# A change to a kernel

A Trainium2 kernel in raw Bass. Each change is traced through the code before it is run; then its result is given, and at the end why.

## The inputs

From the reference program:

~~~python
D_MODEL = 1024
BATCH = 1
SEQ = 512
DEPTH = 2
GRID_W = 64
CTX_LEN = 256
N_MIXERS = 2
N_A_LAYERS = (DEPTH + 1) // 2
N_B_LAYERS = DEPTH // 2
CHUNK = 64
EPS = 1e-6
N_MOD = 6
A_HEADS = 8
A_DK = D_MODEL // 16
A_DV = D_MODEL // 8
A_PROJ = 2 * A_HEADS * A_DK + 2 * A_HEADS * A_DV + 4 * A_HEADS
CONV_W = 5
B_HEADS = 8
B_DK = D_MODEL // B_HEADS
B_DV = D_MODEL // B_HEADS
B_PROJ = 2 * B_HEADS * B_DK + 2 * B_HEADS * B_DV
ROPE_BASE = 10000.0
N_EXPERTS = 16
EXPERT_FF = D_MODEL
CAPACITY_FACTOR = 2
DEPTH_2 = 1
MIX_WIDTH = D_MODEL
DA_HEADS = 4
DA_QK_DIM = 64
DA_V_DIM = 2 * DA_QK_DIM
DA_WIDTH = DA_HEADS * DA_V_DIM
GLA_HEADS = 4
GLA_V_DIM = 64
GLA_K_DIM = GLA_V_DIM // 2
GLA_WIDTH = GLA_HEADS * GLA_V_DIM
GLA_GATE_RANK = 16
GLA_GATE_NORM = 16.0
GLA_CHUNK = 64
POOL_WINDOWS = (2, 4, 8, 16)
POOL_GROUPS = 4
POOL_WIDTH = MIX_WIDTH - DA_WIDTH - GLA_WIDTH
POOL_GROUP_DIM = POOL_WIDTH // POOL_GROUPS
DA_Q_COLS = DA_HEADS * 2 * DA_QK_DIM
DA_V_COLS = DA_WIDTH
def setup_inputs(seed=0):
    out = dict(first_inputs(seed))
    for name, value in second_inputs(seed + 1).items():
        if name != "x":
            out[name + "_2"] = value
    return out
def setup_inputs(seed=0):
    import zlib
    import numpy as np
    out = dict(_drawn_inputs(seed))
    spreads = {}
    factors = {'norm_mix_g': 4.553,
     'norm_ffn_g': 4.888,
     'mlstm_conv_b': 8.0,
     'mlstm_igate_b': 8.0,
     'mlstm_head_norm_g': 5.833,
     'ret_group_norm_g': 8.0,
     'lambda_vecs_2': 5.166,
     'gla_gate_b_2': 5.596}
    for name, (base, spread) in spreads.items():
        noise = np.random.default_rng([zlib.crc32(name.encode()), seed]).standard_normal(out[name].shape)
        drawn = base * np.exp(spread * noise) if base else spread * noise
        out[name] = jnp.asarray(drawn.astype(out[name].dtype))
    for name, factor in factors.items():
        out[name] = (out[name] * factor).astype(out[name].dtype)
    return out
~~~

## The kernel

This version passes the check below. Parts that the changes do not touch are left out, as marked.

~~~python
from contextlib import ExitStack
import numpy as np
import concourse.bass as bass
from concourse import mybir
F32 = mybir.dt.float32
U32 = mybir.dt.uint32
ACT = mybir.ActivationFunctionType
ALU = mybir.AluOpType
AX_X = mybir.AxisListType.X
P = 128
D = 1024
KT = D // P
LAT, CTX = 512, 256
TOK = LAT + CTX
LT, CT = LAT // P, CTX // P
TT = LT + CT
DEPTH = 2
N_MOD = 6
EPS = 1e-6
HEADS = 8
A_DK, DV = 64, 128
CONV_W = 5
EXPERTS = 16
CAP_LAT, CAP_CTX = 2 * LAT // EXPERTS, 2 * CTX // EXPERTS
GROUP = 32
CHUNK_COLS = 256
# ... lines 27 to 38 left out
    ("lambda_vecs", 256), ("eps", 1), ("quarter", 2), ("token", 4),
]
VEC_AT, VEC_N = {}, 0
for _name, _n in VECTORS:
    VEC_AT[_name] = VEC_N
# ... lines 44 to 50 stand in the diff
        self.nc, self.stage, self.by_name = nc, stage, {}
    def __getitem__(self, name):
        if name not in self.by_name:
            self.by_name[name] = Signals.spare.pop() if Signals.spare else self.nc.alloc_semaphore(f"{self.stage}_{name}")
        return self.by_name[name]
    def release(self):
        Signals.over.extend(self.by_name.values())
    @staticmethod
    def clear_beside(nc):
        numbers = [one.num for one in Signals.over]
        nc.clear_and_free_semaphores(list(Signals.over))
        Signals.spare.extend(Signals.cleared)
        Signals.rounds.append(len(numbers))
        Signals.cleared[:] = [nc.alloc_semaphore(f"spare_{len(Signals.rounds)}_{n}", num=n) for n in numbers]
        Signals.over.clear()
    @staticmethod
    def clear(nc):
        nc.clear_and_free_semaphores(Signals.over + Signals.cleared + Signals.spare)
# ... lines 69 to 74 left out
class Steps:
    def __init__(self, eng, sem, at=0):
        self.eng, self.sem, self.at = eng, sem, at
# ... lines 78 to 81 left out
class Kept:
    def __init__(self, nc, ctx):
        sb = lambda n, s: ctx.enter_context(nc.sbuf_tensor(n, s, F32))
        self.x = sb("x_feat", [P, KT, TOK])
        self.h = sb("h_feat", [P, KT, TOK])
        self.sumsq = sb("sumsq", [P, TOK])
        self.total = sb("total", [P, TT, 2])
        self.vec = sb("vec", [P, VEC_N, 1])
        self.mod = sb("mod", [P, DEPTH, 2, N_MOD * KT, 1])
        self.gain = sb("gain", [P, DEPTH, 2, 2, KT, 1])
        self.cond = sb("cond", [P, KT, 32])
        self.ident = sb("ident", [P, P])
        self.ones = sb("ones", [P, P])
        self.router = sb("router", [P, DEPTH, KT, EXPERTS])
        self.router_landed = nc.alloc_semaphore("router_landed")
# ... lines 97 to 101 left out
def square_sums(ctx, nc, K, name, parts, ready, sq=None, pairs=False, open_end=False):
    if sq is None:
        sq = ctx.enter_context(nc.sbuf_tensor(f"{name}_sq", [P, 2, TOK], F32))
    def squares(act, sig, c=None):
# ... lines 106 to 126 left out
class Feed:
    SLOTS = 4
    def __init__(self, nc, ctx, name, layers, slots=None):
        self.layers = layers
        self.first = [0]
        for w, _, _ in layers:
            self.first.append(self.first[-1] + w.shape[0])
        words = max(kt * cols for _, kt, cols in layers)
        self.slots = slots
        if slots is None:
            self.slots = ctx.enter_context(nc.sbuf_tensor(f"{name}_slots", [P, self.SLOTS, words], F32))
        self.sig = Signals(nc, name)
        self.landed = [self.sig[f"landed_{s}"] for s in range(self.SLOTS)]
        self.at = 0
        self.asked = 0
# ... lines 142 to 153 left out
    def fill(self, sp, free, limit=None, layer=None):
# ... lines 155 to 162 left out
    def wait(self, eng, c, layer=None):
# ... lines 164 to 167 left out
    def release(self):
        self.sig.release()
class Modulations:
    def __init__(self, nc, ctx, K, dram, sig, name, parts):
        sb = lambda n, s: ctx.enter_context(nc.sbuf_tensor(f"{name}_{n}", s, F32))
        pb = lambda n, s: ctx.enter_context(nc.psum_tensor(f"{name}_{n}", s, F32))
        self.K, self.dram, self.sig, self.parts = K, dram, sig, parts
        self.w = sb("ada_w", [P, KT, D])
        self.row = sb("ada_row", [P, D // 4])
        self.ps, self.ps_t = pb("ada_ps", [P, 512]), pb("ada_pst", [P, 512])
    def products(self, pe, n, landed):
        sig = self.sig
# ... lines 180 to 189 left out
    def evacuate(self, dve, n):
        dve.wait_ge(self.sig["ada_product"], n + 1)
        dve.tensor_copy(self.row[:], self.ps[:, 0:D // 4]).then_inc(self.sig["ada_row"], 1)
        self.finish(dve, n)
    def finish(self, dve, n):
        sig, K = self.sig, self.K
        layer, part = self.parts[n]
        dve.wait_ge(sig["ada_turned"], n + 1)
        turned = self.ps_t[:, 0:2 * P].rearrange("p (b c r) -> p c b r", b=2, c=4)
# ... lines 199 to 203 left out
        if part in (1, 4):
            ins.then_inc(sig["ada_scale"], 1)
            dve.wait_ge(sig["ada_scale"], sum(p in (1, 4) for _, p in self.parts[:n + 1]))
# ... lines 207 to 212 left out
class SideModulations(Modulations):
    PIECES = 4
    def __init__(self, nc, ctx, K, dram, sig, name, parts, room=None, rooms=None, row=None, bank=None):
        sb = lambda n, s: ctx.enter_context(nc.sbuf_tensor(f"{name}_{n}", s, F32))
        self.K, self.dram, self.sig, self.parts = K, dram, sig, parts
        self.rooms = rooms or [(sb("ada_w", [P, 2, D])[:] if room is None else room).rearrange("p q (c n) -> p q c n", c=4)]
        self.row = sb("ada_row", [P, D // 4]) if row is None else row
        if bank is None:
            bank = ctx.enter_context(nc.psum_tensor(f"{name}_ada_ps", [P, 512], F32))
        self.bank = bank
        self.ps, self.ps_t = bank[:, 0:256], bank[:, 256:512]
    def load(self, eng, m):
        r = m % len(self.rooms)
        if m >= len(self.rooms):
            eng.wait_ge(self.sig["ada_piece"], m - len(self.rooms) + 1)
        layer, part = self.parts[m // self.PIECES]
        p = m % self.PIECES
        eng.dma_start(self.rooms[r], self.dram["ada_w"][N_MOD * layer + part][:, 2 * p:2 * p + 2].rearrange("p q (c n) -> p q c n", c=4)
                      ).then_inc(self.sig[f"ada_landed_{r}"], 16)
    def piece(self, pe, m):
        sig = self.sig
# ... lines 234 to 238 left out
        for q in range(2):
            k = 2 * p + q
            for c in range(4):
                mm = pe.matmul(self.ps[32 * c:32 * c + 32, :], self.K.cond[:, k], self.rooms[r][:, q, c],
                               start=(k == 0), stop=(k == KT - 1), skip_group_check=True)
        mm.then_inc(sig["ada_piece"], 1)
    def turn(self, pe, n):
        pe.wait_ge(self.sig["ada_row"], n + 1)
        for b in range(2):
            mm = pe.transpose(self.ps_t[:, b * P:(b + 1) * P], self.row[:, b * P:(b + 1) * P], self.K.ident[:])
        mm.then_inc(self.sig["ada_turned"], 1)
    def keep_row(self, dve, n):
# ... lines 251 to 269 stand in the diff
            if m >= R:
                sp.wait_ge(self.sig["used"], m - R + 1)
            layer, part, n = self.tiles[m]
            sp.dma_start(self.rooms[m % R], self.dram["ada_t"][ROW_PARTS.index((layer, part)) * KT + n]
                         ).then_inc(self.sig[f"landed_{m % R}"], 16)
            self.asked += 1
    def load_behind(self, sp, where):
        if where in self.until:
            self.load_to(sp, self.until[where][1] + len(self.rooms))
    def silu(self, act):
        act.wait_ge(self.sig["cond"], 16 * len(self.conds))
        for cond in self.conds:
            ins = act.activation(cond, cond, ACT.Silu)
        ins.then_inc(self.sig["silu"], 1)
    def work(self, dve, where):
        K, sig = self.K, self.sig
        for m in range(*self.until.get(where, (0, 0))):
            layer, part, n = self.tiles[m]
            room = self.rooms[m % len(self.rooms)]
# ... lines 289 to 297 stand in the diff
                g = VEC_AT["norm_mix_g" if part == 1 else "norm_ffn_g"] + layer * KT
                for r in range(len(self.conds)):
                    dve.scalar_tensor_tensor(K.gain[:, layer, part // 3, r, :, 0], K.mod[:, layer, r, part * KT:(part + 1) * KT, 0],
                                             1.0, K.vec[:, g:g + KT, 0], ALU.add, ALU.mult)
class LateShift:
    CUTS = ((0, 4), (4, 6), (6, 8))
    def __init__(self, nc, K, dram, sixth, last):
        self.K, self.dram, self.sig, self.rooms = K, dram, Signals(nc, "late"), (sixth, last)
    def tile(self, k):
        return self.rooms[0][:, k] if k < 6 else self.rooms[1][:, k - 6]
    def load(self, eng):
        for n, (a, b) in enumerate(self.CUTS):
            room = self.rooms[0][:, a:b] if b <= 6 else self.rooms[1][:, a - 6:b - 6]
            eng.dma_start(room, self.dram["ada_w"][0][:, a:b]).then_inc(self.sig[f"landed_{n}"], 16)
    def borrow(self, row, bank):
        self.row, self.ps, self.ps_t = row, bank[:, 0:256], bank[:, 256:512]
    def tensor(self, pe):
        sig = self.sig
# ... lines 316 to 322 left out
        pe.wait_ge(sig["row"], 1)
        for b in range(2):
            mm = pe.transpose(self.ps_t[:, b * P:(b + 1) * P], self.row[:, b * P:(b + 1) * P], self.K.ident[:])
        mm.then_inc(sig["turned"], 1)
    def keep_row(self, dve):
        dve.wait_ge(self.sig["product"], 1)
        dve.tensor_copy(self.row[:], self.ps).then_inc(self.sig["row"], 1)
    def finish(self, dve):
        K = self.K
        dve.wait_ge(self.sig["turned"], 1)
        turned = self.ps_t.rearrange("p (b c r) -> p c b r", b=2, c=4)
# ... lines 334 to 337 left out
def first_stage(nc, K, dram, prefetch):
    sig = Signals(nc, "first")
    with ExitStack() as ctx:
        mods = Modulations(nc, ctx, K, dram, sig, "mod0", [(0, 1)])
        ps_q = ctx.enter_context(nc.psum_tensor("first_psq", [P, 1024], F32))
        ps_c = ctx.enter_context(nc.psum_tensor("first_psc", [P, 512], F32))
        root = K.total[:, 0:TT, 0]
        halves = ((0, KT // 2), (KT // 2, KT))
        with nc.Block() as block:
            @block.sync
            def _(sp):
# ... lines 349 to 352 left out
                for n, (a, b) in enumerate(halves):
                    sp.dma_start(mods.w[:, a:b], dram["ada_w"][1][:, a:b]).then_inc(sig[f"w_{n}"], 16)
# ... lines 355 to 357 left out
            def _(act):
# ... lines 359 to 362 left out
                ins.then_inc(sig["cond"], 1)
# ... lines 364 to 375 left out
            def _(pe):
# ... lines 377 to 388 left out
                pe.wait_ge(sig["cond"], 1)
                pe.wait_ge(sig["ident"], 16)
                mods.products(pe, 0, lambda k: pe.wait_ge(sig[f"w_{k // 4}"], 16) if k % 4 == 0 else None)
            @block.vector
            def _(dve):
                dve.memset(K.cond[:], 0.0).then_inc(sig["cleared"], 1)
# ... lines 395 to 399 left out
class Seven:
    FIRST, LATER, SPREAD = (1, 2, 5, 6, 7, 3, 4), (1, 6, 5, 7, 2, 3, 4), (1, 5, 2, 6, 7, 3, 4)
    def __init__(self, nc, ctx, K, dram, name, feed, rhs, sums, evacuate, make=True, by_token=False, mods=(), on_scalar=None,
# ... lines 403 to 406 left out
        self.before, self.weights_first = before, weights_first
# ... lines 408 to 412 left out
        self.nc, self.K, self.feed, self.rhs, self.sums, self.evacuate = nc, K, feed, rhs, sums, evacuate
        self.make, self.by_token, self.mods, self.on_scalar = make, by_token, mods, on_scalar
        self.after, self.beside, self.limit, self.norm, self.awake, self.late = after, beside or {}, limit, norm, awake, late
# ... lines 416 to 422 left out
        self.sig = Signals(nc, name)
# ... lines 424 to 439 left out
        self.ps = ps if ps is not None else ctx.enter_context(nc.psum_tensor(f"{name}_ps", [P, 7, 512], F32))
        self.side = SideModulations(nc, ctx, K, dram, self.sig, name, mods, **(side or {})) if mods else None
# ... lines 442 to 470 left out
        rows = slice(j * self.hk, (j + 1) * self.hk)
# ... lines 472 to 474 left out
    def bank(self, c, n):
# ... lines 476 to 497 left out
        sig, feed, beside, limit = self.sig, self.feed, self.beside, self.limit
# ... lines 499 to 519 left out
        sig, apart, K = self.sig, self.apart, self.K
# ... lines 521 to 586 left out
        sig, apart = self.sig, self.apart
# ... lines 588 to 610 left out
        sig, A = self.sig, self.A
# ... lines 612 to 623 left out
        sig, B = self.sig, lambda j, i: self.B(j, i, c)
# ... lines 625 to 635 left out
    def vector(self, dve):
        sig, B, norm, per = self.sig, self.B, self.norm, self.per
        first, fifth, U, V = self.first, self.fifth, self.U, self.V
        bank, made = self.bank, self.made
# ... lines 640 to 708 left out
    def release(self):
        self.feed.done()
        self.sig.release()
# ... lines 712 to 733 left out
    for S in stages:
# ... lines 735 to 740 left out
    for room, n, half in rooms:
# ... lines 742 to 761 left out
class Norm:
    def __init__(self, K, segments, gain, shift, given=False, late=None):
        self.K, self.segments, self.gain, self.shift, self.given, self.late = K, segments, gain, shift, given, late
        self.tiles = segments[-1][1] // P
    def begin(self, nc, ctx, sig, name, ps, columns):
        self.sig, self.ps, self.columns = sig, ps, columns
# ... lines 768 to 773 left out
        K, sig = self.K, self.sig
# ... lines 775 to 785 left out
        K, sig = self.K, self.sig
# ... lines 787 to 801 left out
        K, sig, n = self.K, self.sig, self.tiles
# ... lines 803 to 822 left out
class LateDouble:
    items = 3
    def __init__(self, K, rhs, sums, once, scale, mean, s, diag):
        self.K, self.rhs, self.sums, self.once, self.scale = K, rhs, sums, once, scale
        self.mean, self.s, self.diag = mean, s, diag
    def begin(self, nc, ctx, sig, name):
        self.sig = sig
        self.bank = ctx.enter_context(nc.psum_tensor(f"{name}_norm_ps", [P, 512], F32))
# ... lines 831 to 834 left out
    def vector_begin(self, dve, sig=None):
        K, sig = self.K, self.sig
# ... lines 837 to 851 left out
    begun = False
    def tensor(self, pe, c, p):
        sig = self.sig
# ... lines 855 to 875 left out
        K = self.K
# ... lines 877 to 883 left out
            pool.tensor_tensor(rows, rows, self.scale.unsqueeze(1).to_broadcast([P, 2, LAT]), ALU.mult).then_inc(sig["rows"], 1)
class LateNorm:
    SUMMED = KT - 2
    def __init__(self, K, gain, scale, root, diag, sq, ready):
        self.K, self.gain, self.scale, self.root, self.diag, self.sq, self.ready = K, gain, scale, root, diag, sq, ready
    def begin(self, nc, ctx, sig, name):
        self.sig = sig
        self.bank = ctx.enter_context(nc.psum_tensor(f"{name}_norm_ps", [P, 512], F32))
# ... lines 892 to 896 left out
        K, sig = self.K, self.sig
# ... lines 898 to 913 left out
        K, sig = self.K, self.sig
# ... lines 915 to 923 left out
        K, sig = self.K, self.sig
# ... lines 925 to 935 left out
    def __init__(self, nc, ff, late, last):
        self.ff, self.late, self.last = ff, late, last
        self.sig = Signals(nc, "gate")
# ... lines 939 to 943 left out
    def silu(self, act, c):
        act.wait_ge(self.sig["scaled"], c + 1)
        act.activation(self.rows(c), self.rows(c), ACT.Silu).then_inc(self.sig["silu"], 1)
# ... lines 947 to 972 left out
def modulated_norm(K, layer, part, segments, given=False, late=None):
    return Norm(K, segments, lambda r, k: K.gain[:, layer, part, r, k, :],
                lambda r, k: K.mod[:, layer, r, 3 * part * KT + k, :], given, late)
def sums_beside(ctx, nc, K, name, width, upto=KT):
# ... lines 977 to 980 left out
def add_gated(K, layer, part):
    def evacuate(dve, step, n, a, b, psum, extra):
        cuts = [a] + [LAT] * (a < LAT < b) + [b]
        for a0, b0 in zip(cuts, cuts[1:]):
            gate = K.mod[:, layer, int(a0 >= LAT), (3 * part + 2) * KT + n, :]
            xv = K.x[:, n, a0:b0]
            if extra is not None:
                step(dve.scalar_tensor_tensor(xv, extra[:, a0 - a:b0 - a], gate, xv, ALU.mult, ALU.add))
            ins = dve.scalar_tensor_tensor(xv, psum[:, a0 - a:b0 - a], gate, xv, ALU.mult, ALU.add)
        return ins
    return evacuate
# ... lines 992 to 1002 left out
COPIES = 4
GATE, UP, DOWN = 0, 1, 2
def route(nc, K, dram, layer, nt, streams, sorting, sorting_landed, ids, shift_rows, xs, xs_made, next_gather,
# ... lines 1006 to 1008 left out
    sig = Signals(nc, name)
    router = K.router[:, layer]
    with ExitStack() as ctx:
# ... lines 1012 to 1021 left out
        R = 2 * EXPERTS * COPIES
        G = nt // 2
# ... lines 1024 to 1028 left out
        turning = sb("work", [P, LAT])
        work = turning[0:R]
# ... lines 1031 to 1042 left out
        turned = [ps[:, 0:G * EXPERTS].rearrange("p (g e) -> p g e", e=EXPERTS) for ps in (ps_l, ps_c)]
# ... lines 1044 to 1244 left out
                    dve.tensor_scalar(ids["rows"][:, groups], turned[0][:, groups], 4.0, K.col("quarter", r), ALU.mult,
                                      ALU.add).then_inc(sig["ids"], 1)
                dve.tensor_copy(ids["place"][:, :, :, 0], turned[0])
                dve.wait_ge(sig["turned"], 2)
                dve.tensor_copy(ids["gates"][:, :, :, 0], turned[1])
# ... lines 1250 to 1258 left out
def words_of(room, *sizes):
    parts, at = [], 0
    for n in sizes:
        parts.append(room[:, at:at + n])
        at += n
    return parts
class Experts:
    BESIDE = (((), (0, 1, 2), (3, 4, 11), (5, 6, 12)), ((0, 1, 2, 3, 4, 5, 6, 7, 8, 9, 14, -1), (10,), (11,), (12,)))
    def __init__(self, nc, K, dram, layer, room, slots, late=0):
        self.layer, self.room, self.SLOTS, self.dram = layer, room, slots, dram
        self.sig = Signals(nc, f"moe{layer}")
        self.homes = [room[:, n * 2 * D:(n + 1) * 2 * D].rearrange("p (m d) -> p m d", m=2)
                      for n in range(min(slots, room.shape[1] // (2 * D)))]
        flat_h = K.h[:].rearrange("p k t -> p (k t)")
        self.guests = [flat_h[:, n * 2 * D:(n + 1) * 2 * D].rearrange("p (m d) -> p m d", m=2) for n in range(3)]
        if layer == 1:
            self.guests.append(K.x[:, :, LAT:TOK].rearrange("p (m q) c -> p m q c", m=2))
        self.AHEAD = slots + len(self.guests)
        self.in_h = range(slots, slots + 3)
        self.late = tuple(range(slots - late, slots))
        self.paired = min(slots, room.shape[1] // (2 * D))
        self.loads, self.landing = [0] * self.AHEAD, {}
        self.landed = [self.sig[f"w_landed_{s}"] for s in range(self.AHEAD)]
        order = [(0, GATE)]
        for e in range(EXPERTS):
            order.append((e, UP))
            if e + 1 < EXPERTS:
                order.append((e + 1, GATE))
            order.append((e, DOWN))
        self.first_chunk = {what: 4 * n for n, what in enumerate(order)}
        self.source = [e * 12 + 4 * part + c for e, part in order for c in range(4)]
# ... lines 1290 to 1297 left out
    def load(self, sp, n, count=1):
        source, at = self.source[n], self.slot(n)
        weights = self.dram[f"experts{self.layer}"]
        chunk = weights[source // 2, :, 2 * (source % 2):2 * (source % 2 + count)]
        to = self.home(n)
        if count == 2:
            to = self.room[:, at * 2 * D:(at + 2) * 2 * D].rearrange("p (m d) -> p m d", d=D)
        if len(to.shape) == 4:
            to, chunk = to.rearrange("p m q c -> p (m q) c"), chunk.rearrange("p m (q c) -> p (m q) c", q=4)
        sp.dma_start(to, chunk).then_inc(self.landed[at], 16)
        self.loads[at] += 1
        for i in range(count):
            self.landing[n + i] = (at, self.loads[at])
# ... lines 1311 to 1332 left out
def experts_stage(nc, K, dram, layer, segments, W, then=None, feed_next=None):
# ... lines 1334 to 1336 left out
    G = ns // GROUP
# ... lines 1338 to 1343 left out
    used_up = lambda e, part: first_chunk[e, part] + 4
    with ExitStack() as ctx:
        sb = lambda n, s, t=F32: ctx.enter_context(nc.sbuf_tensor(f"{name}_{n}", s, t))
        rows_id = sb("rows_id", [P, G, EXPERTS], U32)
        gates = sb("gates", [P, G, EXPERTS, 1])
# ... lines 1349 to 1351 left out
        sig = W.sig
        sorting = sb("sorting", [P, 2 + 3 * EXPERTS])
        rows = K.sumsq[:].rearrange("p (g n) -> p g n", g=G) if both else sb("rows", [P, G, QUARTER])[:]
# ... lines 1355 to 1364 left out
        with ExitStack() as sub:
            sbs = lambda n, s: sub.enter_context(nc.sbuf_tensor(f"{name}_{n}", s, F32))
# ... lines 1367 to 1389 left out
            def product(pe, e, part, chunks=range(4), groups=range(G)):
                for c in chunks:
# ... lines 1392 to 1396 left out
                    for m in range(2):
                        k = 2 * c + m
                        for g in groups:
                            turned = hid_t[:, g] if part == DOWN else xs[:, e % 2, g]
# ... lines 1401 to 1411 left out
            room = lambda u: (1, 3, 5, 6)[u % 4]
# ... lines 1413 to 1415 left out
            tiles = lambda r: streams[r][1] - streams[r][0]
            span = lambda u: tiles(units[u][0]) * P
            end_span = lambda u: tiles(at_end[u][0]) * P
            with nc.Block() as block:
# ... lines 1420 to 1646 left out
                def _(dve):
# ... lines 1648 to 1656 left out
                    def add_sum(k):
                        turned = block_turns[k % 2]
# ... lines 1659 to 1663 left out
                    def add_alone(e, batch):
# ... lines 1665 to 1667 left out
                        for u in batch:
                            dve.wait_ge(sig["alone_turned"], at + u + 1)
                            add(*units[u], room(u)).then_inc(sig["alone_summed"], 1)
# ... lines 1671 to 1673 left out
                    def turn_rows(e):
# ... lines 1675 to 1678 left out
                        if e >= 2:
                            dve.wait_ge(sig["w_used"], used_up(e - 2, UP))
# ... lines 1681 to 1704 left out
                    for e in range(EXPERTS):
# ... lines 1706 to 1713 left out
                        dve.wait_ge(sig["w_used"], used_up(e, UP))
                        dve.wait_ge(sig["silu"], e + 1)
# ... lines 1716 to 1729 left out
                        elif e < LATE:
                            dve.wait_ge(sig["w_used"], used_up(e, DOWN))
# ... lines 1732 to 1736 left out
                    if both:
                        for k in range(3, KT):
                            add_sum(k)
                        dve.wait_ge(sig["w_used"], used_up(LAST, DOWN))
# ... lines 1741 to 1743 left out
                    for u, (r, dt) in enumerate(at_end):
                        dve.wait_ge(sig["turned"], u + 1)
# ... lines 1746 to 1759 left out
    rows = slice(32 * d, 32 * d + HEADS)
# ... lines 1761 to 1763 left out
def mlstm_gates(nc, ctx, K, dram, w, landed, gate_rows, gate_tok, v, chunks):
    R = 32 + HEADS
# ... lines 1766 to 1770 left out
    ps = ctx.enter_context(nc.psum_tensor("gates_ps", [P, 1024], F32))
    ps_t = ctx.enter_context(nc.psum_tensor("gates_pst", [P, 2, 512], F32))
    shares = ps_t[:].rearrange("p b n -> p (b n)")
    adder = sb("adder", [P, P])
    turned = [ps_t[:, n, 0:m * TT * R].rearrange("p (u r) -> p u r", r=R) for n, m in ((0, 2), (1, 1))]
# ... lines 1776 to 1795 left out
    def turn(pe, sig):
        pe.wait_ge(sig["m_exp"], 1)
        for n, u, rows in ((0, 0, gate_rows[:, 0]), (0, 1, gate_rows[:, 2]), (1, 0, weights[:, 1])):
            for tt in range(TT):
                mm = pe.transpose(turned[n][:, u * TT + tt], rows[:, tt * P:(tt + 1) * P], K.ident[0:R, 0:R])
        mm.then_inc(sig["turned"], 1)
# ... lines 1802 to 1843 left out
        dve.sem_inc(sig["rows"], 1)
        dve.memset(v[:, :, :, DV], 1.0)
    def keep_turned(dve, sig):
        dve.wait_ge(sig["turned"], 1)
        dve.tensor_copy(gate_tok[:, 0:2 * TT], turned[0])
        dve.tensor_copy(gate_tok[:, 2 * TT:3 * TT], turned[1])
    def store(pool, sig):
        pool.wait_ge(sig["m_exp"], 1)
        for d in range(2):
            rows, to = slice(32 * d, 32 * d + HEADS), slice(d * HEADS, (d + 1) * HEADS)
            pool.dma_start(dram["top_scratch"][to], gate_rows[rows, 1]).then_inc(sig["stored"], 16)
# ... lines 1855 to 1857 left out
    def load(sp, sig):
        sp.wait_ge(sig["stored"], 96)
        for h in range(4):
            load_e(sp, dram, chunks, h)
        for i in range(2):
# ... lines 1863 to 1876 stand in the diff
    with ExitStack() as ctx:
# ... lines 1878 to 1889 stand in the diff
                    side.load(sp, m)
# ... lines 1891 to 1903 stand in the diff
                gates["store"](pool, sig)
            @block.tensor
            def _(pe):
                gates["logits"](pe, sig)
                for u in range(pairs):
# ... lines 1909 to 1912 left out
                    for i in range(2):
                        if (u, i) == (0, 1):
                            gates["add_shares"](pe, sig)
# ... lines 1916 to 1919 left out
                    if u in pieces:
                        side.piece(pe, pieces[u])
                    if u == TURN:
                        gates["turn"](pe, sig)
                    if u in turns:
                        side.turn(pe, turns[u])
# ... lines 1926 to 1931 stand in the diff
                    act.wait_ge(sig["pair_done"], u + 1)
                    act.activation(v[:, m:m + 2, 2 * c:2 * c + 2, 0:DV], product(u).rearrange("p m (h c) -> p m h c", h=2),
                                   ACT.Copy).then_inc(sig["psum_free"], 1)
                    if u == STABILISE:
                        gates["stabiliser"](act, sig)
                    if u in exps_of:
                        for d in range(2):
                            exps(act, chunks, gate_tok, exps_of[u], d, range(TT))
                    if u == SILU:
                        act.wait_ge(sig["conv"], 2 * (CONV_W + 1))
                        conv_silu(K, qk, act, KT // 2 - 1)
                        act.preload_act_table_set("natural_log_exp_and_others")
            @block.vector
            def _(dve):
# ... lines 1946 to 1960 stand in the diff
    for tap in range(CONV_W + 1):
        for i in range(2):
            n = 2 * c + i
            w = K.vec[:, VEC_AT["conv_w"] + min(tap, CONV_W - 1) * KT + n, :]
            src = qk[:, n, min(tap, CONV_W - 1):min(tap, CONV_W - 1) + WIDE]
            if tap == 0:
                dve.tensor_scalar(conv[:, i], src, w, None, ALU.mult).then_inc(sig["conv"], 1)
                continue
            dve.wait_ge(sig["conv"], before + 2 * tap - 1 + i)
            if tap < CONV_W - 1:
                dve.scalar_tensor_tensor(conv[:, i], src, w, conv[:, i], ALU.mult, ALU.add).then_inc(sig["conv"], 1)
                continue
            (a, b), off = (BOTH[0], 0) if tap == CONV_W - 1 else (BOTH[1], 2)
            dve.scalar_tensor_tensor(qk[:, n, a:b], src[:, a + off:b + off], w, conv[:, i, a + off:b + off],
                                     ALU.mult, ALU.add).then_inc(sig["conv"], 1)
# ... lines 1976 to 1983 left out
def add_mask(dve, chunks, h):
    sig = chunks["sig"]
# ... lines 1986 to 1988 left out
        ins = dve.tensor_tensor(e, e, chunks["mask"][:, d].unsqueeze(1).to_broadcast([P, TT, P]), ALU.add)
    ins.then_inc(sig["masked"], 1)
# ... lines 1991 to 1996 left out
def exps(act, chunks, gate_tok, h, d, tiles):
    sig, E = chunks["sig"], chunks["E"]
    act.wait_ge(sig["masked"], h + 1)
    for t in tiles:
        at = slice(t * P, (t + 1) * P)
        ins = act.activation(E[:, h % 4, d, at], E[:, h % 4, d, at], ACT.Exp, bias=gate_tok[:, t, 32 * d + h:32 * d + h + 1])
    if d == 1 and t == TT - 1:
        ins.then_inc(sig["exped"], 1)
def scale_q(dve, chunks, qk, p):
    sig, W = chunks["sig"], chunks["W"]
    dve.wait_ge(sig[f"w_{p % 2}"], 64 * (p // 2 + 1))
    for d in range(2):
        ins = dve.scalar_tensor_tensor(W[p % 2][:, d], W[p % 2][:, d], A_DK ** -0.5, qk[:, p, 0:TOK], ALU.mult, ALU.mult)
    ins.then_inc(sig["q_scaled"], 1)
def mlstm_attention(nc, K, dram, qk, v, o, gate_room, gate_tok, feed, o_slots, chunks, load_beside):
    sig, E, W, decay = (chunks[n] for n in ("sig", "E", "W", "decay"))
# ... lines 2013 to 2016 left out
    with ExitStack() as ctx:
        sb = lambda n, s: ctx.enter_context(nc.sbuf_tensor(f"mlstm_{n}", s, F32))
        room = feed.slots[:, 2:4].rearrange("p s n -> p (s n)")
# ... lines 2020 to 2026 left out
        ps = pb("ps", [P, 8, 512])
# ... lines 2028 to 2040 left out
        work = chunks["work"]
# ... lines 2042 to 2048 left out
            if (c, p) == (0, 2):
                gated(eng, HEADS)
                eng.wait_ge(sig["state"], STEPS * PAIRS)
                eng.wait_ge(sig["o_kept"], 2 * HEADS)
        squares, add_squares = square_sums(ctx, nc, K, "mout", [(k, 0, TOK) for k in range(KT - 2)],
# ... lines 2054 to 2063 stand in the diff
            s = 3 * (h % 2) + slot
            return [(h // 2 + 1, s)] if h // 2 + 1 < PAIRS and s < STEPS else []
        with nc.Block() as block:
            @block.sync
            def _(sp):
                for h in range(HEADS - 4):
# ... lines 2070 to 2073 left out
                    if h % 2 == 0:
                        c = h // 2 + 2
                        sp.wait_ge(sig["o_made"], 4 * (c - 1))
                        sp.dma_start(o_slots[c % 2], dram["mlstm_o"][c]).then_inc(sig[f"o_landed_{c % 2}"], 16)
# ... lines 2078 to 2086 left out
            def _(pe):
# ... lines 2088 to 2136 left out
                def outs(h, q):
# ... lines 2138 to 2147 left out
                    if q == 0:
                        pe.wait_ge(sig["q_scaled"], p + 1)
# ... lines 2150 to 2368 left out
MLSTM_ROOMS = (3 * TOK, KT * (TOK + 6), TT * HEADS * (DV + 1), KT * TOK, Feed.SLOTS * KT * CHUNK_COLS)
def mlstm_layer(nc, K, dram, W):
    with ExitStack() as ctx:
        sb = lambda n, s: ctx.enter_context(nc.sbuf_tensor(n, s, F32))
        gate_room, qk_room, v, o, slots = words_of(W.room, *MLSTM_ROOMS)
        gate_room = gate_room.rearrange("p (a t) -> p a t", a=3)
        gate_rows = gate_room[0:32 + HEADS]
        gate_tok = sb("gate_tok", [P, 3 * TT, 32 + HEADS])
        qk_room = qk_room.rearrange("p (k t) -> p k t", k=KT)
        qk = qk_room[:, :, 0:TOK]
        v = v.rearrange("p (t h c) -> p t h c", t=TT, h=HEADS)
        o = o.rearrange("p (k t) -> p k t", k=KT)
        feed = Feed(nc, ctx, "feed_m", [(dram[n], KT, CHUNK_COLS) for n in ("mlstm_qk", "mlstm_v", "mlstm_w_out")],
                    slots.rearrange("p (s n) -> p s n", s=Feed.SLOTS))
        gates_sig = Signals(nc, "gates")
        gate_w = gate_tok[:].rearrange("p u r -> p (u r)")[:, 0:KT * 4 * HEADS].rearrange("p (k n) -> p k n", k=KT)
        mlstm_projections(nc, K, dram, feed, qk_room, v, o, gate_room, gate_w, gates_sig["gate_w"])
        with ExitStack() as sub:
            sbs = lambda n, s: sub.enter_context(nc.sbuf_tensor(f"mlstm_{n}", s, F32))
            even = gate_room[:].rearrange("p a t -> p (a t)")[:, 0:2 * TOK].rearrange("p (d t) -> p d t", d=2)
            work = sbs("work", [P, 11 * TOK + 2 * P])[:]
            e, odd, y_first, mask = words_of(work, 8 * TOK, 2 * TOK, TOK, 2 * P)
            chunks = {"sig": Signals(nc, "mlstm"), "E": e.rearrange("p (h d t) -> p h d t", h=4, d=2),
                      "W": [even, odd.rearrange("p (d t) -> p d t", d=2)], "zeroed": W.sig["zeroed"], "work": work,
# ... lines 2393 to 2399 stand in the diff
        feed.release()
def mlstm_projections(nc, K, dram, feed, qk, v, o, gate_room, gate_w, gate_w_landed):
    with ExitStack() as ctx:
        v_flat, gate_flat = v[:].rearrange("p t h c -> p (t h c)"), gate_room[:].rearrange("p a t -> p (a t)")
        late = LateShift(nc, K, dram, v_flat[:, 0:6 * D].rearrange("p (k n) -> p k n", k=6),
                         gate_flat[:, 0:2 * D].rearrange("p (k n) -> p k n", k=2))
        def prefetch(sp):
            late.load(sp)
            feed.fill(sp, 0)
        first_stage(nc, K, dram, prefetch)
        with ExitStack() as early:
            halves = four_sums((o[:].rearrange("p k t -> p (k t)"), 4, TOK // 2))
            conv = early.enter_context(nc.sbuf_tensor("conv", [P, 2, WIDE], F32))
            ROUNDS, PER_PAIR = KT // 2, 2 * (CONV_W + 1)
            def load_gates(sp, sig):
                sp.dma_start(gate_w, dram["gate_w"]).then_inc(gate_w_landed, 16)
# ... lines 2416 to 2432 left out
            def silu(act, sig, c):
                if c >= 1:
                    act.wait_ge(sig["conv"], PER_PAIR * c)
                    conv_silu(K, qk, act, c - 1)
# ... lines 2437 to 2441 left out
class Rope:
    def __init__(self, nc, ctx, dram):
        sb = lambda n, s: ctx.enter_context(nc.sbuf_tensor(f"rope_{n}", s, F32))
        self.dram = dram
        self.cos, self.sin, self.swapped = sb("cos", [P, LAT]), sb("sin", [P, LAT]), sb("swapped", [P, 2, 4, LAT])
# ... lines 2447 to 2463 left out
    def load_k(self, k):
        def work(pool, sig):
            for t, n in ((self.cos, "cos"), (self.sin, "sin")):
                pool.dma_start(t[:], self.dram[n]).then_inc(sig["rope_tables"], 16)
            self.swap(pool, sig, k, None)
        return work
    def turn_k(self, k):
        def work(dve, sig, c):
            if c in (1, 2):
                dve.wait_ge(sig["rope_tables"], 32)
                self.turn(dve, sig, k, c - 1)
        return work
    def load_q(self, q, made):
        def work(pool, sig):
            self.swap(pool, sig, q, made)
        return work
    def turn_q(self, q):
        def work(dve, sig, c):
            if c in (1, 2):
                self.turn(dve, sig, q, c - 1)
        return work
RETENTION_ROOMS = (HEADS * LAT, TT * D, HEADS * LAT, HEADS * TOK, Feed.SLOTS * KT * CHUNK_COLS)
# ... lines 2486 to 2489 left out
def retention_layer(nc, K, dram, W, feed):
    SCALE = DV ** -0.5
    NT = 5 * P + 4
    with ExitStack() as ctx:
# ... lines 2494 to 2504 left out
        def centre(dve, landed, sum_made, c):
            g, t = divmod(c, TT // 2)
            tiles, heads = slice(t, TT, TT // 2), slice(g * HEADS // 2, (g + 1) * HEADS // 2)
# ... lines 2508 to 2519 left out
        with ExitStack() as sub:
            s = sub.enter_context(nc.sbuf_tensor("rkv_s", [P, 2 * 3 * KT // 2 * CHUNK_COLS], F32))[:]
            keep = sub.enter_context(nc.sbuf_tensor("rkv_keep", [P, 4 * TOK // 2], F32))[:]
            cond = sub.enter_context(nc.sbuf_tensor("rkv_cond", [P, D], F32))[:]
            tiles = sub.enter_context(nc.sbuf_tensor("rkv_tiles", [P, 2 * D], F32))[:]
            end_of_room = W.room[:, sum(RETENTION_ROOMS):]
            plan = [(("rk", 0, "end"), 4)]
            for c, last in ((1, 4), (2, 4), (3, 2)):
# ... lines 2528 to 2534 stand in the diff
                    hooks["sync"] = lambda sp, _: rows.load_first(sp)
                    hooks["scalar"] = lambda act, _, c: rows.silu(act) if c == 0 else None
                def loads(sp, c, _):
                    if c >= 1:
                        rows.load_behind(sp, (name, c - 1, "c11"))
                        rows.load_behind(sp, (name, c - 1, "end"))
                    elif name == "rv":
                        rows.load_behind(sp, ("rk", KT // 2 - 1, "end"))
                    rows.load_behind(sp, (name, c, "u"))
# ... lines 2544 to 2599 left out
        sig = rsig
        with ExitStack() as sub:
            sbs = lambda n, s: sub.enter_context(nc.sbuf_tensor(f"reta_{n}", s, F32))
            work = sbs("work", [P, 64 * P])[:]
# ... lines 2604 to 2868 left out
def hybrid_tables(nc, ctx, dram, mixed):
# ... lines 2870 to 2878 left out
    def load(pool, sig):
        for n in ("w_lr", "bucket", "rel_bias", "never", "gla_gate_w", "spread", "back", "reverse", "keep", "causal", "heads"):
            dst = T[n] if n in ("bucket", "never") else T[n][:]
            pool.dma_start(dst, dram[n]).then_inc(sig["tables"], 16)
        pool.memset(T["pool_w"][:], 0.0).then_inc(sig["pool_clear"], 1)
        pool.wait_ge(sig["pool_clear"], 1)
        for g in range(4):
            rows = slice(64 * (g % 2), 64 * (g % 2) + 64)
            pool.dma_start(T["pool_w"][rows, g // 2, 64 * (g % 2):64 * (g % 2) + 64], dram["pool_w"][g]
                           ).then_inc(sig["pool_w"], 16)
    T["load"], T["count"] = load, 11 * 16
    return T
def hybrid_mixers(nc, K, dram, feed, f, v, mixed, T, sig, rooms):
    H, C, PAD = DA_HEADS, GLA_CHUNK, 16
    N, W, NB = LAT // C, GLA_HEADS * GLA_DV, 5 * P
# ... lines 2894 to 2906 left out
        ps = ctx.enter_context(nc.psum_tensor("hym_ps", [P, 8, 512], F32))
# ... lines 2908 to 3409 left out
class HybridStart:
    FF, SUMS, ROWS, SLOTS, REST = (0, 11264), (11264, 15360), (16384, 20480), (20480, 28672), (28672, 30720)
    def __init__(self, nc, ctx, K, dram, room):
        self.room = room
        part = lambda at: room[:, at[0]:at[1]]
        self.ff = part(self.FF).rearrange("p (k t) -> p k t", t=LAT)
        self.sums = four_sums((part(self.SUMS), 4, LAT // 2))
        self.rows = part(self.ROWS).rearrange("p (k t) -> p k t", t=LAT)
        self.mixers = room[:, self.SUMS[0]:self.ROWS[1]]
        self.gains = ctx.enter_context(nc.sbuf_tensor("hy_gains", [P, KT, 1], F32))
        self.feed = Feed(nc, ctx, "feed_h", [(dram[n], KT, CHUNK_COLS) for n in ("hy_in", "hy_v", "hy_w_out")],
                         part(self.SLOTS).rearrange("p (s n) -> p s n", s=Feed.SLOTS))
def hybrid_block(nc, K, dram, out, then):
# ... lines 3423 to 3430 left out
    with ExitStack() as ctx:
        feed, ff = then.feed, then.ff
        f, mixed = ff[:, 0:14], ff[:, 14:14 + KT]
        with ExitStack() as early:
            once = early.enter_context(nc.sbuf_tensor("hy_once", [P, LAT], F32))
# ... lines 3436 to 3459 left out
        slots.append(ctx.enter_context(nc.sbuf_tensor("feed_f_slot", [P, words], F32))[:])
# ... lines 3461 to 3687 left out
~~~

## The check

Each version is built for the chip and then run in the instruction-level simulator with its race detector on. The run must end, and the outputs must be finite and agree with the reference within bounds. A version can fail by a data race, a semaphore race, a deadlock, NaN or inf, wrong values, a read of memory that it has not written, or a refusal by the build. The simulator fills memory that was never written with NaN and refuses most reads of bytes that still belong to an earlier tile.

## Change 1, to the kernel above

~~~diff
--- before.py
+++ after.py
@@ -44,7 +44,8 @@
     VEC_N += _n
 BOTH = ((0, LAT), (LAT, TOK))
 LATENT = ((0, LAT),)
-ROW_PARTS = [(1, 2), (1, 3), (1, 4), (1, 5)]
+ROW_PARTS = [(1, n) for n in range(N_MOD)]
+ROWS_EARLY = 2
 class Signals:
     over, cleared, spare, rounds = [], [], [], []
     def __init__(self, nc, stage):
@@ -251,19 +252,19 @@
         dve.wait_ge(self.sig["ada_piece"], self.PIECES * (n + 1))
         dve.tensor_copy(self.row[:], self.ps).then_inc(self.sig["ada_row"], 1)
 class RowModulations:
-    def __init__(self, nc, K, dram, parts, conds, rooms, plan, junk=None):
-        self.K, self.dram, self.parts, self.conds, self.rooms, self.junk = K, dram, parts, conds, rooms, junk
-        self.sig = Signals(nc, "rows")
+    def __init__(self, nc, K, dram, parts, conds, rooms, plan, products=None):
+        self.K, self.dram, self.parts, self.conds, self.rooms, self.products = K, dram, parts, conds, rooms, products
+        self.sig = Signals(nc, f"rows_{len(conds)}")
         self.tiles = [(layer, part, n) for layer, part in parts for n in range(KT)]
         self.until, at = {}, 0
         for where, count in plan:
             self.until[where] = (at, at + count)
             at += count
         self.asked = 0
-    def load_first(self, sp):
+    def load_first(self, sp, rooms=None):
         for r, cond in enumerate(self.conds):
             sp.dma_start(cond, bass.AP(self.dram["cond_rows"].tensor, r * D, [[0, P], [1, D]])).then_inc(self.sig["cond"], 16)
-        self.load_to(sp, len(self.rooms))
+        self.load_to(sp, rooms or len(self.rooms))
     def load_to(self, sp, end):
         while self.asked < min(end, len(self.tiles)):
             m, R = self.asked, len(self.rooms)
@@ -289,9 +290,14 @@
             dve.wait_ge(sig["silu"], 1)
             dve.wait_ge(sig[f"landed_{m % len(self.rooms)}"], 16 * (m // len(self.rooms) + 1))
             for r, cond in enumerate(self.conds):
-                ins = dve.tensor_tensor_reduce(room if self.junk is None else self.junk, room, cond, 1.0,
+                last = cond is self.conds[-1]
+                if not last and m >= 1:
+                    dve.wait_ge(sig["products"], m)
+                ins = dve.tensor_tensor_reduce(room if last else self.products, room, cond, 1.0,
                                                K.col("ada_b", 48 * layer + KT * part + n), ALU.mult, ALU.add,
                                                K.mod[:, layer, r, KT * part + n, :])
+                if not last:
+                    ins.then_inc(sig["products"], 1)
             ins.then_inc(sig["used"], 1)
             if part in (1, 4) and n == KT - 1:
                 dve.wait_ge(sig["used"], m + 1)
@@ -1863,14 +1869,16 @@
             sp.dma_start(chunks["decay"][A_DK * i:A_DK * (i + 1)], dram["decay_scratch"].rearrange("(n i) t -> i n t", i=2)[i:i + 1]
                            .to_broadcast([A_DK, HEADS, TT])).then_inc(chunks["sig"]["decay"], 16)
     return {"load_adder": load_adder, "keep_shares": keep_shares, "add_shares": add_shares, "logits": logits, "turn": turn, "exponential": exponential, "stabiliser": stabiliser, "chain": chain,
-            "keep_turned": keep_turned, "store": store, "load": load}
-def mlstm_values(nc, K, dram, feed, qk, v, o, gate_rows, gate_tok, gate_w, gate_w_landed, chunks, o_slots):
+            "keep_turned": keep_turned, "store": store, "load": load, "used_up": ps[:]}
+def mlstm_values(nc, K, dram, feed, qk, v, o, gate_rows, gate_tok, gate_w, gate_w_landed, chunks, o_slots, room_end):
     _, kt, cols = feed.layers[feed.at]
     pairs = feed.chunks() * TT // 2
     BUFFERS = 3
     sig = Signals(nc, "v")
     o_flat = o[:].rearrange("p k t -> p (k t)")
     conv = o_flat[:, 2 * D:2 * D + 2 * WIDE].rearrange("p (i t) -> p i t", i=2)
+    row_rooms = [o_flat[:, a * D:(a + 1) * D] for a in (5, 4, 2, 3)]
+    row_plan = [("convolved", 2), ("turned", 2), ("masked", 4), ("q_scaled", 5), ("row", 2), ("last", 1)]
     pieces, turns = {0: 0, 1: 1, 2: 2, 3: 3, 6: 4, 7: 5, 8: 6, 9: 7}, {5: 0, 10: 1}
     STABILISE, TURN, SILU = 3, 4, 6
     exps_of = {8: 0, 9: 1, 10: 2}
@@ -1878,12 +1886,15 @@
         gates = mlstm_gates(nc, ctx, K, dram, gate_w, gate_w_landed, gate_rows, gate_tok, v, chunks)
         side = SideModulations(nc, ctx, K, dram, sig, "v", [(0, 4), (0, 5)],
                                o_flat[:, 0:2 * D].rearrange("p (k n) -> p k n", k=2))
+        cond = ctx.enter_context(nc.sbuf_tensor("v_cond", [P, D], F32))[:]
+        rows = RowModulations(nc, K, dram, ROW_PARTS[:ROWS_EARLY], [cond, room_end], row_rooms, row_plan, products=gates["used_up"])
         ps = ctx.enter_context(nc.psum_tensor("v_ps", [P, 3, 512], F32))
         product = lambda u: ps[:, u % BUFFERS].rearrange("p (m n) -> p m n", m=2)
         with nc.Block() as block:
             @block.sync
             def _(sp):
                 gates["load_adder"](sp, sig)
+                rows.load_first(sp, 2)
                 sp.dma_start(chunks["mask"][:], dram["mask"]).then_inc(chunks["sig"]["mask"], 16)
                 feed.fill(sp, 0, feed.first[feed.at + 1])
                 for m in range(4):
@@ -1891,13 +1902,19 @@
                 sp.wait_ge(sig["pair_done"], TT // 2)
                 sp.dma_start(o_slots[0], dram["mlstm_o"][0]).then_inc(chunks["sig"]["o_landed_0"], 16)
                 side.load(sp, 4)
+                sp.wait_ge(sig["conv"], 2 * (CONV_W + 1))
+                rows.load_to(sp, 4)
                 gates["load"](sp, sig)
-                side.load(sp, 5)
+                rows.load_behind(sp, "convolved")
                 sp.wait_ge(sig["turned"], 1)
                 for p in range(2):
                     load_w(sp, dram, chunks, p)
-                for m in range(6, 8):
-                    side.load(sp, m)
+                rows.load_behind(sp, "turned")
+                side.load(sp, 5)
+                rows.load_behind(sp, "masked")
+                side.load(sp, 6)
+                rows.load_behind(sp, "q_scaled")
+                side.load(sp, 7)
                 sp.dma_start(o_slots[1], dram["mlstm_o"][1]).then_inc(chunks["sig"]["o_landed_1"], 16)
             @block.gpsimd
             def _(pool):
@@ -1926,6 +1943,7 @@
             @block.scalar
             def _(act):
                 gates["keep_shares"](act, sig)
+                rows.silu(act)
                 gates["exponential"](act, sig)
                 for u in range(pairs):
                     c, m = divmod(2 * u, TT)
@@ -1946,15 +1964,22 @@
                 gates["chain"](dve, Steps(dve, sig["dve"]), sig)
                 convolve(K, qk, conv, dve, sig, KT // 2 - 1)
                 side.keep_row(dve, 0)
+                rows.work(dve, "convolved")
                 gates["keep_turned"](dve, sig)
+                rows.work(dve, "turned")
                 side.finish(dve, 0)
                 dve.wait_ge(chunks["sig"]["mask"], 16)
                 for h in range(4):
                     add_mask(dve, chunks, h)
+                rows.work(dve, "masked")
                 scale_q(dve, chunks, qk, 0)
+                rows.work(dve, "q_scaled")
                 side.keep_row(dve, 1)
+                rows.work(dve, "row")
                 side.finish(dve, 1)
+                rows.work(dve, "last")
     feed.done()
+    rows.sig.release()
     sig.release()
 CTX_AT, WIDE = LAT + 4, TOK + 2
 def convolve(K, qk, conv, dve, sig, c, before=0):
@@ -2054,10 +2079,8 @@
                                            lambda eng, sig, u: eng.wait_ge(sig["c12" if u % 2 == 0 else "c21"], u // 2 + 1),
                                            sq=work[:, 6 * TOK:8 * TOK].rearrange("p (n t) -> p n t", n=2), open_end=True)
         mout = Seven(nc, ctx, K, dram, "mout", feed, o, four_sums((K.h[:].rearrange("p k t -> p (k t)"), 4, TOK // 2)),
-                     add_gated(K, 0, 0), make="begun", mods=[(1, 0), (1, 1)], ps=ps,
+                     add_gated(K, 0, 0), make="begun", ps=ps,
                      rooms=(work[:, 0:4 * TOK], work[:, 4 * TOK:6 * TOK]), lead=((0, 1), (0, 5), (1, 1)), ready=ready,
-                     side={"room": work[:, 8 * TOK:8 * TOK + 2 * D].rearrange("p (q n) -> p q n", q=2),
-                           "row": work[:, 8 * TOK + 2 * D:8 * TOK + 2 * D + D // 4], "bank": ps[:, 7]},
                      beside={"scalar": squares, "gpsimd": add_squares, "sync_with": load_beside,
                              "sync": lambda sp, _: sp.wait_ge(sig["outs"], last_outs)})
         def step_in(h, slot):
@@ -2393,7 +2416,8 @@
                       "y_first": y_first, "mask": mask.rearrange("p (d t) -> p d t", d=2),
                       "decay": sbs("decay", [P, HEADS, TT])}
             o_slots = [feed.slots[:, s].rearrange("p (k n) -> p k n", k=KT) for s in range(2)]
-            mlstm_values(nc, K, dram, feed, qk_room, v, o, gate_rows, gate_tok, gate_w, gates_sig["gate_w"], chunks, o_slots)
+            mlstm_values(nc, K, dram, feed, qk_room, v, o, gate_rows, gate_tok, gate_w, gates_sig["gate_w"], chunks, o_slots,
+                         words_of(W.room[:, sum(MLSTM_ROOMS):], D)[0])
             gates_sig.release()
             Signals.clear_beside(nc)
             mlstm_attention(nc, K, dram, qk, v, o, gate_room, gate_tok, feed, o_slots, chunks, W.load_beside)
@@ -2528,7 +2552,7 @@
                 plan += [(("rk", c, "u"), 2), (("rk", c, "end"), last)]
             for c in range(TT):
                 plan += [(("rv", c, "u"), 1), (("rv", c, "c11"), 1)]
-            rows = RowModulations(nc, K, dram, ROW_PARTS, [cond], words_of(tiles, D, D) + words_of(end_of_room, D, D), plan)
+            rows = RowModulations(nc, K, dram, ROW_PARTS[ROWS_EARLY:], [cond], words_of(tiles, D, D) + words_of(end_of_room, D, D), plan)
             def beside(name):
                 hooks = {"spare": lambda dve, c, place: rows.work(dve, (name, c, place))}
                 if name == "rk":
~~~

### Trace

1. Hunks in order.
 - `ROW_PARTS` grows to six layer-1 parts; `ROWS_EARLY = 2`.
 - `RowModulations`: `junk` becomes `products`, signals are named by condition count, and `load_first` takes a room count.
 - `work`: all conditions but the last write `self.products` and count in `sig["products"]`; the last writes `room`.
 - `mlstm_gates` hands out `ps[:]`, PSUM `[P, 1024]`, as `used_up`.
 - `mlstm_values`: four rooms in `o_flat`, a plan, `v_cond`, `room_end`, and reordered `side.load` calls on sync.
 - scalar gains `rows.silu`; vector gains six `rows.work` calls; the signals are released.
 - `mout` loses its side modulations (1,0) and (1,1); `mlstm_layer` passes the room's end.
 - retention takes `ROW_PARTS[ROWS_EARLY:]`.

2. Counts. The early parts are (1,0) and (1,1), 16 tiles; the plan gives 2+2+4+5+2+1 = 16. Retention keeps (1,2) to (1,5), 32 tiles; its plan is 4 + (2+4) + (2+4) + (2+2) + 12 = 32. Both agree. Loads use `ROW_PARTS.index((layer, part)) * KT + n`, so (1,2) moves from row 0 to row 16. The code that fills `ada_t` is left out, as is the row count of `cond_rows`, whose row 1 is now read at `r * D`.

3. Do the rooms overlap live data? `o_flat` is 8*768 = 6144 words, so `(5, 4, 2, 3)` gives 5120–6144, 4096–5120, 2048–3072 and 3072–4096. The side room is 0–2048. `conv` is 2048 to 2048 + 2*770 = 3588, overlapping the third and fourth rooms. `load_first(sp, 2)` fills only the first two. The others follow `sp.wait_ge(sig["conv"], 2 * (CONV_W + 1))`, 12: `convolve` has 6 taps times 2 tiles, each incrementing. Its last readers are counted, so this closes.

4. `room_end`: the `MLSTM_ROOMS` sum is 2304 + 6192 + 6192 + 6144 + 8192 = 29024; with D it ends at 30048. Retention uses 28672 + 2048 = 30720 words of the same room, so it fits. Any earlier preload into that tail is in left-out lines.

5. Sync queue against vector.
 - Two condition loads and tiles 0, 1 have no used wait. `silu` waits for `16 * len(self.conds)` = 32, the full total of both DMAs, before either in-place activation.
 - `side.load(4)` waits for piece 3, done at u = 3. The convolution wait needs only vector's `chain` and `convolve`; neither printed part waits for a later sync instruction. `chain` itself is left out.
 - Tiles 2, 3 load, then `gates["load"]`. "convolved" loads to 6: tiles 4, 5 wait `used` 1, 2, which vector gives after `keep_row(0)`, needing pieces 0–3 only.
 - "turned" loads to 8: tiles 6, 7 wait 3, 4. Vector does tiles 2, 3 after `keep_turned`, which waits for the turn at u = 4. Closed.

6. Can the later `side.load(5)` starve the tensor engine in a circle? Piece 5 is at u = 7. Before issuing it, sync needs `used` 4 and piece 4's completion (u = 6), with turn 0 at u = 5. None of these needs piece 5.
 - "masked" loads to 12 and waits `used` 5 to 8. Vector reaches tiles 4–7 after `finish(0)` and `add_mask`; the first needs u = 5, the second the loads already issued.
 - `side.load(6)` waits for piece 5, already fed. "q_scaled" asks min(13+4, 16) = 16, so tiles 12–15 wait `used` 9–12. Vector's tile 8 raises 9, letting tile 12 load before vector waits for it.
 - `side.load(7)` waits for piece 6 at u = 8. Scalar's `exps` from u = 8 needs `masked`, raised earlier by vector.
 - `keep_row(1)` needs piece 7 from u = 9; `finish(1)` needs the turn at u = 10. Tile 15 is last. No cycle appears.

7. Room reuse. Tile 4 waits `used` ≥ 1, raised by the last reduction of tile 0. The first reduction read the room earlier on vector, whose queue the Trainium skill calls strict FIFO. Tile 4 then waits `landed_0` at 16*2 = 32; only one load per room is outstanding, so no partial increments mix. Tile 12 waits for 64, its fourth load. This closes.

8. The new two-condition body. For tile 0 the first reduction writes `products` with no wait; for tile m ≥ 1 it waits `products` ≥ m, ordering the overwrite. The second reads and writes `room` at the same addresses, one to one, after the first's read on the same queue. `cond is self.conds[-1]` compares objects from that very list, so it is true exactly once. Retention's one condition takes `room`, matching its old `junk=None` behaviour.

9. Is the PSUM output legal? `ps[:]` is `[P, 1024]` F32 and `room` is `[P, 1024]`. The Trainium skill's PSUM page allows VectorE to write 4-byte types there; both tensor inputs are in SBUF and start at partition 0. The PSUM page also warns of a collision if another engine touches the bank meanwhile. The tile occupies two banks, beside `ps_t` (2), the side bank (1) and `v_ps` (3): eight, unchanged. `turn` writes `ps_t`, not `ps`. Scalar's `stabiliser` at u = 3 may run beside tile 0's write; its body, and whether it reads `ps`, is left out. Every printed late use avoids that tile.

10. Gain. At m = 15, part 1 and n = 7, `dve.wait_ge(sig["used"], m + 1)` waits for 16, then reads `K.mod` for both r. The r = 0 values come from earlier instructions on the same queue. `K.gain[:, 1, 0, r]` is thus made inside the block, before `mout`, replacing what the removed side work produced.

11. Removed side in `mout`. With empty `mods`, `self.side` is None by `if mods else None`, and the `side` dictionary goes with it. The pieces, turns and row copies share that list, so their waits should leave together; the loops in `Seven` are left out. `sync_with` keeps `load_beside`; how it is invoked without a side is unseen.

12. SBUF growth is `v_cond`, 4096 bytes. Visible words at this point: `Kept` without `vec` 14092, room at least 30720, `work` 8704, `decay` 48, `gate_tok` 720, adder 128, side row 256, `v_cond` 1024: 55692 words, 222768 bytes. `vec` and the remaining gate buffers are not printed, so the total cannot be formed. The passing retention block holds 14092 + 30720 + 6144 + 1536 + 1024 + 2048 = 55564 words plus `vec` and unseen others, so the new figure is only 128 words above that visible part. Space is a real but unproved risk.

13. Semaphores. `rows_2` adds eight, released after the block and before `Signals.clear_beside(nc)`; retention's instance is named `rows_1`. `o_slots[1]` still follows a wait for piece 6 at u = 8, after chunk 1's pairs 3–5. No premature overwrite or clear results.

14. Weighing. No printed line produces a certain failure. The riskiest new access is the product write into `gates_ps` beside scalar's stabiliser; its place after `chain`, `convolve` and `keep_row(0)`, with `turn` in `ps_t`, supports safety but does not show the stabiliser body. Next come SBUF space and the unseen `ada_t` layout. The room reuse, tile counts and sync order close. The forecast is a pass.

Verdict before the run: it passes the check (chance of passing: 75 in 100).

### Result

The version passed the check. It also gave the right result on a Trainium2 chip.

## Why change 1 passed

A near version failed with a data race:

~~~text
RaceCondition: Single-core race (core 0)
WRITE(gates_ps) without proper synchronization with prior op WRITE(gates_ps) which is DVE instruction #188, but this WRITE is only synchronized with DVE instructions through #184.
Prior Instruction I-1468 : DVE TENSOR_TENSOR_REDUCE wait:S[rows_2_landed_0]>=16 out=[dt.float32@gates_ps_set:[[1024, 128], [1, 1024]], dt.float32@mod_set+96:[[192, 128], [1, 1]]] in=[dt.float32@room_set+19808:[[30720, 128], [1, 1024]], dt.float32@v_cond_set:[[1024, 128], [1, 1024]], dt.float32@vec_set+64:[[520, 128], [1, 1]], 1] isa_opcode=174 verify=True op_name=TENSOR_TENSOR_REDUCE rd1_en=True subdim=0 shape=CustomDveShape.TTSS imm2=0.0 row=1 perf_max=0 stateful=False 
[cut]
~~~

From that version to this one:

~~~diff
--- before.py
+++ after.py
@@ -253,6 +253,6 @@
         dve.tensor_copy(self.row[:], self.ps).then_inc(self.sig["ada_row"], 1)
 class RowModulations:
-    def __init__(self, nc, K, dram, parts, conds, rooms, plan, junk=None):
-        self.K, self.dram, self.parts, self.conds, self.rooms, self.junk = K, dram, parts, conds, rooms, junk
+    def __init__(self, nc, K, dram, parts, conds, rooms, plan, products=None):
+        self.K, self.dram, self.parts, self.conds, self.rooms, self.products = K, dram, parts, conds, rooms, products
         self.sig = Signals(nc, f"rows_{len(conds)}")
         self.tiles = [(layer, part, n) for layer, part in parts for n in range(KT)]
@@ -291,7 +291,12 @@
             dve.wait_ge(sig[f"landed_{m % len(self.rooms)}"], 16 * (m // len(self.rooms) + 1))
             for r, cond in enumerate(self.conds):
-                ins = dve.tensor_tensor_reduce(room if self.junk is None else self.junk, room, cond, 1.0,
+                last = cond is self.conds[-1]
+                if not last and m >= 1:
+                    dve.wait_ge(sig["products"], m)
+                ins = dve.tensor_tensor_reduce(room if last else self.products, room, cond, 1.0,
                                                K.col("ada_b", 48 * layer + KT * part + n), ALU.mult, ALU.add,
                                                K.mod[:, layer, r, KT * part + n, :])
+                if not last:
+                    ins.then_inc(sig["products"], 1)
             ins.then_inc(sig["used"], 1)
             if part in (1, 4) and n == KT - 1:
@@ -1883,5 +1888,5 @@
                                o_flat[:, 0:2 * D].rearrange("p (k n) -> p k n", k=2))
         cond = ctx.enter_context(nc.sbuf_tensor("v_cond", [P, D], F32))[:]
-        rows = RowModulations(nc, K, dram, ROW_PARTS[:ROWS_EARLY], [cond, room_end], row_rooms, row_plan, junk=gates["used_up"])
+        rows = RowModulations(nc, K, dram, ROW_PARTS[:ROWS_EARLY], [cond, room_end], row_rooms, row_plan, products=gates["used_up"])
         ps = ctx.enter_context(nc.psum_tensor("v_ps", [P, 3, 512], F32))
         product = lambda u: ps[:, u % BUFFERS].rearrange("p (m n) -> p m n", m=2)
~~~

The place most easily broken is the shared product tile. With conditions `[cond, room_end]`, every tile's first reduction writes its full product over the same `gates_ps`, 16 times. The second reduction writes `room`, which is loaded anew.

What keeps it right is `room if last else self.products`, which takes the second reduction off that tile, and `dve.wait_ge(sig["products"], m)` before each first reduction with m ≥ 1, met by `ins.then_inc(sig["products"], 1)` on the earlier ones.

The near version sent both reductions of every tile to `junk=gates["used_up"]`. Its message names a WRITE of `gates_ps` after DVE #188, itself a `gates_ps` write reading `v_cond`, with the later write synchronized only through #184. The prior instruction waits `rows_2_landed_0` ≥ 16, so it is tile 0's first reduction; the second write is likely tile 0's second, with `room_end`, as nothing stands between them. The message does not print that instruction.

The deciding rule comes from the message: queue order on DVE does not order two writes of the same bytes; a wait or an explicit drain must. The VectorE page says the per-op DRAIN is no data-visibility fence, but it measures read-after-write, not this write-after-write.

The trace in hindsight. Step 8 decided it: the second reduction goes to `room`, which removes the pair that the message reports, and the wait on `products` ≥ m orders the overwrites that remain. No count in the trace proves wrong: 16 and 32 tiles, 12 convolution increments, 29024 and 30048 words, 55692 against 55564 recount.

Step 8 also sets the second reduction's `room` write against the first's read "on the same queue"; this run accepts that pair, in which the second reduction itself reads the same view of `room` that it overwrites. Step 10 accounts for the r = 0 values by queue order; that alone would not cover a read after a write, but the wait for `used` 16 does, because a later reduction on the same in-order queue raises it.

Step 9 left `stabiliser` open, step 12 the SBUF total, step 2 the `ada_t` and `cond_rows` layout, step 4 earlier use of the room's end, step 11 the loops in `Seven`; all rested on left-out lines. The pass settles them for the check, and the correct chip result agrees. Step 14 ranked the scalar collision as riskiest, while the near version broke on DVE's own repeated write.

To carry over. When several VectorE instructions use one scratch tile as an unwanted output, check that a wait that covers the previous writer, or an explicit drain, stands before each overwrite, even on the same queue.
